# A change to a kernel

A Trainium2 kernel in raw Bass. Each change is traced through the code before it is run; then its result is given, and at the end why.

## The inputs

From the reference program:

~~~python
D_MODEL = 1024
BATCH = 1
SEQ = 512
DEPTH = 2
N_EVEN = (DEPTH + 1) // 2
N_ODD = DEPTH // 2
MIX_WIDTH = D_MODEL
HALF = MIX_WIDTH // 2
ML_HEADS = 4
ML_HD = HALF // ML_HEADS
ML_CHUNK = 64
FOX_HEADS = 8
FOX_HD = HALF // FOX_HEADS
FOX_QBLOCK = 128
SSM_HEADDIM = 64
SSM_HEADS = HALF // SSM_HEADDIM
SSM_GROUPS = 2
SSM_HPG = SSM_HEADS // SSM_GROUPS
SSM_STATE = 128
SSM_CONV = 4
SSM_CHUNK = 128
SSM_CONV_CH = HALF + 2 * SSM_GROUPS * SSM_STATE
POOL_WINDOWS = (2, 4, 8, 16)
POOL_GROUPS = 4
POOL_GW = HALF // POOL_GROUPS
D_FF = 256 * ((8 * D_MODEL // 3 + 255) // 256)
FFN_CONV = 3
EVEN_IN = 4 * HALF + 2 * ML_HEADS + 3 * HALF + FOX_HEADS
ODD_IN = HALF + SSM_CONV_CH + SSM_HEADS + HALF
LN_EPS = 1e-5
ALPHA = (2.0 * DEPTH) ** 0.25
BETA = (8.0 * DEPTH) ** -0.25
DEPTH_2 = 1
GDN_HEADS = 8
GDN_DK = 128
GDN_DV = 128
GDN_CONV = 4
GDN_CHUNK = 64
DSA_HEADS = 8
DSA_KV_HEADS = 2
DSA_DH = 128
IDX_HEADS = 8
IDX_DIM = 64
TOPK_MAX = 256
Q_BLOCK = 128
D_FF_2 = 2816
def setup_inputs(seed=0):
    out = dict(first_inputs(seed))
    for name, value in second_inputs(seed + 1).items():
        if name != "x":
            out[name + "_2"] = value
    return out
def setup_inputs(seed=0):
    import zlib
    import numpy as np
    out = dict(_drawn_inputs(seed))
    spreads = {}
    factors = {'ev_ml_norm': 8.0,
     'od_conv_b': 5.307,
     'od_d_skip': 7.016,
     'od_ssm_norm': 6.774,
     'od_pool_b': 6.859,
     'ffn_conv_b': 4.346,
     'norm1_g_2': 3.493,
     'gdn_norm_g_2': 7.94,
     'idx_k_norm_g_2': 6.529,
     'branch_gate_b_2': 8.0,
     'norm2_g_2': 11.831,
     'ffn_conv_b_2': 11.519,
     'final_g_2': 8.267}
    for name, (base, spread) in spreads.items():
        noise = np.random.default_rng([zlib.crc32(name.encode()), seed]).standard_normal(out[name].shape)
        drawn = base * np.exp(spread * noise) if base else spread * noise
        out[name] = __import__('jax').numpy.asarray(drawn.astype(out[name].dtype))
    for name, factor in factors.items():
        out[name] = (out[name] * factor).astype(out[name].dtype)
    return out
~~~

## The kernel

This version passes the check below. Parts that the changes do not touch are left out, as marked.

~~~python
from contextlib import ExitStack
import numpy as np
import concourse.bass as bass
from concourse import mybir
ALU = mybir.AluOpType
ACT = mybir.ActivationFunctionType
F32 = mybir.dt.float32
BF16 = mybir.dt.bfloat16
F32R = mybir.dt.float32r
AX_X = mybir.AxisListType.X
P = 128
SEQ = 512
TILES = SEQ // P
DM = 1024
DC = DM // P
# ... lines 16 to 25 left out
SLOTS = 6
# ... lines 27 to 29 left out
ML_HEADS, FOX_HEADS, SSM_HEADS, GDN_HEADS, DSA_HEADS, IDX_HEADS = 4, 8, 8, 8, 8, 8
POOL_WINDOWS = (2, 4, 8, 16)
BLOCK = 32
XBC_AT = (0, 1, 2, 3, 4, 6, 5, 7)
# ... lines 34 to 42 left out
FIRST, _u = {}, 0
for _name, _n in RUNS:
    FIRST[_name] = _u
    _u += _n
COUNT = dict(RUNS)
UNITS = _u
COLS = [
# ... lines 50 to 57 left out
for _name, _n in COLS:
    COL[_name] = _c
    _c += _n
NCOL = _c
K_ID, K_MT, K_MQ, K_CNT, K_SEL = 0, P, 2 * P, 3 * P, 3 * P + 64
K_PICK = K_SEL + 8 * P
NCONST = K_PICK + 16
class Counts:
    def __init__(self, marks):
        self.marks, self.n = marks, 0
    def next(self, *key):
        self.n += 1
        if key:
            self.marks[key] = self.n
        return 1
    def mark(self, *key):
        self.marks[key] = self.n
    def find(self, *key):
        return self.marks.get(key, 1)
def build_program(nc, stream, params, brow, poolw, consts, xt, xn, gains, out, marks):
    with ExitStack() as ctx:
        def sb(name, shape, dt=F32):
            return ctx.enter_context(nc.sbuf_tensor(name, shape, dt))
        def sem(name):
            return ctx.enter_context(nc.semaphore(name))
        arena = sb("arena", [P, 62, SEQ])
        with nc.sbuf_tensor("ring", [P, SLOTS, 8 * P], F32) as ring:
# ... lines 85 to 87 left out
        with nc.sbuf_tensor("scratch", [P, 16, SEQ], F32) as scratch:
# ... lines 89 to 91 left out
        par = sb("par", [P, NCOL])
        con = sb("con", [P, NCONST])
        idb = sb("idb", [P, P], BF16)
        mtb = sb("mtb", [P, P], BF16)
        mqb = sb("mqb", [P, P], BF16)
        ones = sb("ones", [P, SEQ])
        inv128 = sb("inv128", [P, P])
        small = sb("small", [P, 256])
        pw = sb("pw", [P, TILES, P])
        bank = [ctx.enter_context(nc.psum_tensor(f"bank{b}", [P, SEQ], F32)) for b in range(8)]
        ident = con[:, K_ID:K_ID + P]
        ident8 = con[0:8, K_ID:K_ID + 8]
        def sel(h, n=8):
            return con[0:n, K_SEL + h * P:K_SEL + (h + 1) * P]
        def pick(k):
            return con[:, K_PICK + 8 - k:K_PICK + 16 - k]
        def col(name, j=0, p0=0, p1=P):
            return par[p0:p1, COL[name] + j:COL[name] + j + 1]
        U, MIX = arena[:, 8:16, :], arena[:, 16:24, :]
        def by_token(c0, n=TILES):
            return arena[:, c0:c0 + 2 * n, :].rearrange("p (t a) n -> p t (a n)", a=2)
        XT, XN, OUT = by_token(0), by_token(24), by_token(24)
        GB = by_token(20, 2)
        def stats(tt, a, b):
# ... lines 116 to 121 stand in the diff
        units_done, whi_done, wlo_done = sem("units_done"), sem("weights_high_done"), sem("weights_low_done")
        tensor_out, scalar_out, vector_out, gpsimd_out = sem("tensor_out"), sem("scalar_out"), sem("vector_out"), sem("gpsimd_out")
        tensor_at, scalar_at, vector_at, gpsimd_at = (Counts(marks.setdefault(n, {})) for n in ("tensor", "scalar", "vector", "gpsimd"))
        SCALAR, VECTOR = (scalar_out, scalar_at), (vector_out, vector_at)
        out_sem = sem("out_sem")
        x_sem = [sem(f"input_loaded{q}") for q in range(4)]
        nloads = 2
        ctx.enter_context(nc.allow_low_precision(reason="0/1 and mask constants"))
        block = ctx.enter_context(nc.Block())
# ... lines 131 to 176 stand in the diff
        RSTD = arena[:, 55, :]
        gate = arena[:, 8:12, :]
        bias_v = arena[:, 20:22, :]
        hid, acc, sg = arena[:, 24:24 + FC, :], arena[:, 46:50, :], arena[:, 50:52, :]
        xbc, ys = arena[:, 24:32, :], arena[:, 32:36, :]
        xv = arena[:, 36:40, :]
        pbuf = [arena[:, 44 + 2 * g:46 + 2 * g, :].rearrange("p a n -> p (a n)") for g in range(6)]
        iq, ikp, dq, dk = arena[:, 24:28, :], arena[:, 28:30, :], arena[:, 30:38, :], arena[:, 38:40, :]
# ... lines 185 to 230 left out
        def bank_of(name, j):
# ... lines 232 to 235 left out
            if name == "z1":
                return bank[6 + j % 2]
            if name in ("small2", "iq", "dq", "dk"):
                return bank[(FIRST[name] - FIRST["small2"] + j) % 4]
            return bank[j % 4 if name[:2] == "up" else (FIRST[name] + j) % 4]
        def moving_bank(name, tt):
            return (1 + tt) % 4 if name == "mv" else 4 + tt
# ... lines 243 to 249 stand in the diff
            return parts_space[layer][1 + which // 2][:, which % 2 * SEQ:(which % 2 + 1) * SEQ]
        ml_order = [(h, j) for h in range(ML_HEADS) for j in range(TILES)]
        ML_STEPS = len(ml_order)
# ... lines 253 to 264 left out
        ml_evacuate = {x // 2 + 1: unit for x in range(2 * ML_SLOTS) for unit, k in ml_pieces[x] if k == DC - 1}
        MO_FIRST, MO_STEP = 2, 7
        mo_pieces = {MO_FIRST + MO_STEP * j + x: [(("mo", j), k) for k in ks] for j in range(4) for x, ks in enumerate(((0, 1), (2,), (3,), (4, 5), (6,), (7,)))}
# ... lines 268 to 281 stand in the diff
        ssm_square = arena[:, 57:61, :]
        Z_STEP = 6
        z_pieces = {Z_STEP * j + x: [(j, k) for k in ks] for j in range(4) for x, ks in enumerate(((0, 1), (2,), (3,), (4, 5), (6,), (7,)))}
# ... lines 285 to 292 left out
        fox_steps = [dict(w=(i + 1) * P, q=fq[64 * e:64 * e + 64, c, i * P:(i + 1) * P], k=fk[64 * e:64 * e + 64, c, 0:(i + 1) * P],
                          more=[(spread_rows(0, 2 * c + e), parts(0, 1)[0:72, 0:(i + 1) * P], 0, (i + 1) * P), (idb[:], mqb[:], i * P, (i + 1) * P)],
                          v=[fv[:, j, 128 * c + 64 * e:128 * c + 64 * e + 64] for j in range(i + 1)], ob=1, oc=i * P, side=slice(64 * e, 64 * e + 64),
                          claim=i == fox_tiles(c)[0], last=i == fox_tiles(c)[-1] and e == 1, o=c, dst=4 + c)
                     for c in range(4) for i in fox_tiles(c) for e in (0, 1)]
        dsa_steps = [dict(w=(i + 1) * P, q=dq[:, h, i * P:(i + 1) * P], k=dk[:, h // 4, 0:(i + 1) * P],
                          mask=madd[:, i, 0:(i + 1) * P] if i else mqb[:],
                          v=[dv[:, j, (h // 4) * P:(h // 4 + 1) * P] for j in range(i + 1)], ob=h % 2, oc=i * P, start=True, stop=True,
                          claim=i == 0, last=i == TILES - 1, o=h, dst=h)
# ... lines 302 to 305 left out
        dsa_evacuate = {n + 1: j for n, done in dsa_pieces.items() for j, k in done if k == DC - 1}
        for n, st in enumerate(fox_steps):
# ... lines 308 to 313 stand in the diff
            def claim(b):
                if b in reader:
                    (semaphore, at), key = reader[b]
                    pe.wait_ge(semaphore, at.find(*key))
            def unit_split(u):
                pe.wait_ge(wlo_done, u + 1)
            def products(out, wcols, xs3, first, last):
                (ah, al), (bh, bl) = wcols, xs3
                nc.tensor.matmul(out, ah, bh, start=first, stop=False)
                nc.tensor.matmul(out, ah, bl, start=False, stop=False)
                return nc.tensor.matmul(out, al, bh, start=False, stop=last)
            def run_units(name, prog, operand=None, after=None, j0=0, middle=None):
                for j in range(j0, COUNT[name]):
# ... lines 327 to 337 left out
                    m.then_inc(units_done, 1)
# ... lines 339 to 430 left out
            def turn(name, tt):
                src = XN if name[:3] == "rms" else XT
# ... lines 433 to 458 left out
            def opening_by_pairs(norm, units):
# ... lines 460 to 468 left out
                for n, (name, j, _, _) in enumerate(units):
# ... lines 470 to 476 left out
                for name, j, prog, key in units:
                    stretch(name, j, 2, 4, 3).then_inc(units_done, 1)
                    reader[int(bank_of(name, j).name[4:])] = (prog, key)
            def ssd():
                z_piece(0, 0)
                z_piece(0, 1)
# ... lines 483 to 496 stand in the diff
                            if st["j"] == 0:
                                pe.wait_ge(scalar_out, scalar_at.find("xbc", 4 + st["h"] // 4))
                                pe.wait_ge(scalar_out, scalar_at.find("xbc", 6 + st["h"] // 4))
                            m = nc.tensor.matmul(bank[b][:, 0:W], st["k"], st["q"], start=True, stop=True)
                            m.then_inc(tensor_out, tensor_at.next("ssd", "s", n))
                            reader[b] = (SCALAR, ("ssd", "kept", st["at"]))
                    for j, k in z_pieces.get(n, ())[:1]:
                        z_piece(j, k)
                    if n % 2 and n >= 5:
                        pair = [(n - 5, ssm_steps[n - 5]), (n - 4, ssm_steps[n - 4])]
                        st = pair[0][1]
                        if st["first"]:
                            claim(st["num"])
                            pe.wait_ge(vector_out, vector_at.find("xp", st["out"]))
                        for k, st in pair:
                            pe.wait_ge(vector_out, vector_at.find("ssd", "p", k))
                        for k, st in pair:
                            m = nc.tensor.matmul(bank[st["num"]][st["side"], st["j"] * P:], st["v"], ssm_p(k), start=st["first"], stop=st["last"])
                        m.then_inc(tensor_out, tensor_at.next("ssd", "pv", n - 4))
                        tensor_at.mark("ssd", "pv", n - 5)
# ... lines 517 to 557 left out
            def attention(name, steps, between=None):
                N = len(steps)
                for n in range(N + 4):
                    if n < N:
                        st, b = steps[n], steps[n]["lb"]
                        claim(b)
                        W = st["w"]
# ... lines 565 to 633 left out
            def mlstm():
                for n in range(ML_SLOTS):
                    if n < ML_STEPS:
                        h, j = ml_order[n]
                        c0, b = j * P, 2 if n % 2 == 0 else 6
# ... lines 639 to 646 left out
                        m.then_inc(tensor_out, tensor_at.next("ml", "e", n))
# ... lines 648 to 650 left out
                        m.then_inc(tensor_out, tensor_at.next("ml", "s", n))
# ... lines 652 to 663 left out
                        m.then_inc(tensor_out, tensor_at.next("ml", "pv", k))
# ... lines 665 to 673 left out
                    m.then_inc(tensor_out, tensor_at.next("ml", "floor", h))
# ... lines 675 to 679 left out
                    nc.tensor.matmul(bank[7][:], ones[:, 0:P], ml_sums(h), start=True, stop=True).then_inc(tensor_out, tensor_at.next("ml", "den", h))
# ... lines 681 to 738 left out
            token_products("out0", out0_part, "ln1_0", tiles=((1, 2, 0), (3,)))
# ... lines 740 to 763 left out
                    m.then_inc(tensor_out, tensor_at.next("xt", c))
# ... lines 765 to 826 left out
            if True:
# ... lines 828 to 889 left out
                for c, g, part in gdn_order:
# ... lines 891 to 899 left out
                    elif part == 1:
                        claim(b)
                        pe.wait_ge(gpsimd_out, gpsimd_at.find("t5", t))
                        at = scores[2 * c + g]
# ... lines 904 to 921 left out
                    elif part == 3:
                        claim(b)
                        pe.wait_ge(vector_out, vector_at.find("t6", t))
                        at = scores[2 * c + g]
                        four(b, lambda hh: at[:, hh, 64:P], lambda hh: t6[:, hh, :], 64, 64).then_inc(tensor_out, tensor_at.next("x6", t))
# ... lines 927 to 933 left out
                        four(b, lambda hh: G["x6"][:, hh, :], lambda hh: u[:, hh, 64:P], 64, 64).then_inc(tensor_out, tensor_at.next("y6", t))
# ... lines 935 to 980 left out
                token_products("out2", out2_part, "rms2", head=4, tiles=((0, 1, 2), (3,)), ahead=((1, 0), (2, 0), (3, 0)))
# ... lines 982 to 984 left out
        def _(act):
            A = nc.scalar.activation
            split = [0]
            def split_units(end):
                for v in range(split[0], min(end, UNITS - 1) + 1):
                    act.wait_ge(ring_sem[v % SLOTS], 16 * (v // SLOTS + 1))
                    A(whi[:, v % SLOTS, :], ring[:, v % SLOTS, :], ACT.Copy).then_inc(whi_done, 1)
                split[0] = max(split[0], end + 1)
# ... lines 993 to 1020 left out
            def double_norm():
# ... lines 1022 to 1037 left out
                def turned(tt, g):
                    act.wait_ge(tensor_out, tensor_at.find("turned", "rms1", tt, g))
                    for c in range(4 * g, 4 * g + 4):
                        src, cs = bank[2 * tt + g][:, (c % 4) * P:(c % 4 + 1) * P], slice(tt * P, (tt + 1) * P)
# ... lines 1042 to 1066 left out
            def token_norm(name, nxt, eps, gain, bias=None):
# ... lines 1068 to 1072 left out
                def turned(tt, g):
                    act.wait_ge(tensor_out, tensor_at.find("turned", nxt, tt, g))
                    for c in range(4 * g, 4 * g + 4):
                        A(U[:, c, tt * P:(tt + 1) * P], bank[2 * tt + g][:, (c % 4) * P:(c % 4 + 1) * P], ACT.Identity, scale=col(gain, c),
                          bias=0.0 if bias is None else col(bias, c)).then_inc(scalar_out, scalar_at.next("x32", nxt, tt, g))
# ... lines 1078 to 1096 left out
            def attention(name, steps, between=None, ahead=None):
                N = len(steps)
                for n in range(N + 4):
# ... lines 1100 to 1107 left out
                    if n < N:
                        st, W = steps[n], steps[n]["w"]
# ... lines 1110 to 1116 left out
            def paired_attention(between):
                N = len(fox_steps)
                for n in range(N + 9):
# ... lines 1120 to 1129 left out
                    if n < N:
                        st, W = fox_steps[n], fox_steps[n]["w"]
# ... lines 1132 to 1143 left out
                        act.wait_ge(tensor_out, tensor_at.find("ml", "e", n))
# ... lines 1145 to 1161 left out
                    act.wait_ge(tensor_out, tensor_at.find("ml", "floor", h))
# ... lines 1163 to 1167 left out
                    act.wait_ge(tensor_out, tensor_at.find("ml", "pv", 4 * h + 3))
# ... lines 1169 to 1177 left out
            def beside_fox(n):
                head_norms(ML_SLOTS + n)
                key_unit(ML_SLOTS + n)
                if n in mo_evacuate:
                    j = mo_evacuate[n]
                    act.wait_ge(units_done, FIRST["mo"] + j + 1)
                    A(gate[:, j, :], bank[7][:], ACT.Exp, bias=small[:, 32 + j:33 + j], scale=-1.0).then_inc(scalar_out, scalar_at.next("read", "mo", j))
# ... lines 1185 to 1188 left out
                if n - 2 in mo_evacuate:
# ... lines 1190 to 1193 left out
                    A(gate[:, j, :], gate[:, j, :], ACT.Exp, scale=-1.0).then_inc(scalar_out, scalar_at.next("mo", "gate", j))
            def mixed_high(k):
                if k == 0:
                    act.wait_ge(units_done, FIRST["mo"] + COUNT["mo"])
                act.wait_ge(*((vector_out, vector_at.find("gated0", k)) if k < 4 else (scalar_out, scalar_at.find("fox", "o", k - 4))))
                A(xhi[:, k, :], MIX[:, k, :], ACT.Copy).then_inc(scalar_out, scalar_at.next("xh", "mix0", k))
            def ssd():
                for n in range(SSM_SLOTS):
                    if n < len(ssm_steps):
                        st, W = ssm_steps[n], SEQ - ssm_steps[n]["j"] * P
# ... lines 1204 to 1213 stand in the diff
                    if n in z_evacuate:
                        j = z_evacuate[n]
                        unit_done("z1", j)
                        A(gate[:, j, :], bank_of("z1", j)[:], ACT.Exp, scale=-1.0).then_inc(scalar_out, scalar_at.next("z1", "exp", j))
                    if n - 1 in z_evacuate:
                        j = z_evacuate[n - 1]
                        act.wait_ge(vector_out, vector_at.find("z1", "one", j))
                        A(gate[:, j, :], gate[:, j, :], ACT.Ln).then_inc(scalar_out, scalar_at.next())
                        act.wait_ge(scalar_out, scalar_at.n)
                        A(gate[:, j, :], gate[:, j, :], ACT.Exp, scale=-1.0).then_inc(scalar_out, scalar_at.next("z1", "gate", j))
# ... lines 1224 to 1232 left out
            def operand_high(k):
                if k == 4:
                    act.wait_ge(units_done, FIRST["z1"] + COUNT["z1"])
# ... lines 1236 to 1298 left out
            if True:
# ... lines 1300 to 1305 left out
                for j in range(8 + 1):
# ... lines 1307 to 1311 left out
                    if j < 8:
                        at = XBC_AT[j]
                        unit_done("xbc", j)
                        A(xbc[:, at, :], bank_of("xbc", j)[:], ACT.Identity, bias=col("xbc_conv", 5 * at + 4), scale=col("xbc_conv", 5 * at + 3)).then_inc(scalar_out, scalar_at.next("xa", j))
                    if j >= 1:
                        at = XBC_AT[j - 1]
# ... lines 1318 to 1353 left out
                def index_relus(first):
                    for n in range(first, first + 4):
                        W = (index_steps[n][0] + 1) * P
# ... lines 1357 to 1469 left out
                        act.wait_ge(tensor_out, tensor_at.find("x6", t))
                        A(G["x6"][64:128, :, :], tile(b)[0:64, :, 0:64], ACT.Copy).then_inc(scalar_out, scalar_at.next("x6", t))
# ... lines 1472 to 1509 left out
            A(OUT[:, TILES - 1, 0:SEQ], OUT[:, TILES - 1, 0:SEQ], ACT.Copy, scale=stats(TILES - 1, 15, 16)).then_inc(scalar_out, scalar_at.next("out", TILES - 1))
        @block.gpsimd
        def _(pool):
            nc.gpsimd.memset(inv128[:], 1.0 / P).then_inc(gpsimd_out, gpsimd_at.next())
            nc.gpsimd.memset(ones[:], 1.0).then_inc(gpsimd_out, gpsimd_at.next("filled"))
# ... lines 1515 to 1518 left out
            def residual(n, name):
                pool.wait_ge(gb_sem, 16 * (n + 1))
                pool.wait_ge(tensor_out, tensor_at.find("turned", name, TILES - 1, 1))
                for tt in range(TILES):
                    for i, op in enumerate((ALU.mult, ALU.add)):
                        for half in (0, 1):
                            h = slice(half * SEQ, (half + 1) * SEQ)
                            if i:
                                pool.wait_ge(gpsimd_out, gpsimd_at.find("gained", name, tt, half))
                            nc.gpsimd.tensor_tensor(XT[:, tt, h], XT[:, tt, h], GB[:, i, h], op).then_inc(gpsimd_out, gpsimd_at.next("gained" if i == 0 else "shifted", name, tt, half))
                gpsimd_at.mark("res", name)
            residual(0, "ln1_0")
            gpsimd_at.mark("stage", "ln2_0")
            pool.wait_ge(tensor_out, tensor_at.find("stage", "ln2_0"))
# ... lines 1533 to 1538 stand in the diff
            pool.wait_ge(tensor_out, tensor_at.find("stage", "rms1"))
            pool.wait_ge(scalar_out, scalar_at.find("stage", "rms1"))
            pool.wait_ge(vector_out, vector_at.find("stage", "rms1"))
# ... lines 1542 to 1544 left out
            for i in range(2 * TILES):
                pool.wait_ge(vector_out, vector_at.find("score", i))
                for b in range(4):
                    q = slice(b * BLOCK, (b + 1) * BLOCK)
# ... lines 1549 to 1604 left out
        def _(dve):
            V = nc.vector
            STT = nc.vector.scalar_tensor_tensor
            split = [0]
            def split_units(end):
                for v in range(split[0], min(end, UNITS - 1) + 1):
                    dve.wait_ge(whi_done, v + 1)
                    V.tensor_tensor(wlo[:, v % SLOTS, :], ring[:, v % SLOTS, :], whi[:, v % SLOTS, :], ALU.subtract).then_inc(wlo_done, 1)
                split[0] = max(split[0], end + 1)
# ... lines 1614 to 1683 left out
            def double_norm(ready):
# ... lines 1685 to 1698 left out
                def layered(tt):
# ... lines 1700 to 1771 left out
                        dve.wait_ge(tensor_out, tensor_at.find("ml", "s", n))
                        if j == 0 and h >= 2:
                            dve.wait_ge(tensor_out, tensor_at.find("ml", "den", h - 2))
                        if n >= 3:
                            dve.wait_ge(tensor_out, tensor_at.find("ml", "pv", n - 3))
                            dve.wait_ge(vector_out, vector_at.n)
                        V.tensor_tensor(ml_p(n), ml_weights(n), bank[3][:, 0:SEQ - j * P], ALU.mult).then_inc(vector_out, vector_at.next("ml", "p", n))
# ... lines 1779 to 1781 left out
                        dve.wait_ge(tensor_out, tensor_at.find("ml", "pv", 4 * h))
                        dve.wait_ge(vector_out, vector_at.n)
                        V.tensor_tensor(total, total, ml_p(n - 2), ALU.add).then_inc(vector_out, vector_at.next("ml", "summed", h))
# ... lines 1785 to 1801 left out
                    dve.wait_ge(tensor_out, tensor_at.find("ml", "den", h))
# ... lines 1803 to 1805 left out
                    V.tensor_tensor(D, bank[7][:], D, ALU.max).then_inc(vector_out, vector_at.next("ml", "den", h))
# ... lines 1807 to 1813 left out
            def mixed_low(k):
                dve.wait_ge(scalar_out, scalar_at.find("xh", "mix0", k))
                V.tensor_tensor(xlo[:, k, :], MIX[:, k, :], xhi[:, k, :], ALU.subtract).then_inc(vector_out, vector_at.next("xl", "mix0", k))
            def beside_fox(n):
# ... lines 1818 to 1821 left out
                for k in operand_at.get(n - 1, ()):
# ... lines 1823 to 1830 left out
                    V.tensor_tensor(MIX[:, j, :], MIX[:, j, :], gate[:, j, :], ALU.mult).then_inc(vector_out, vector_at.next("gated0", j))
            def ssd():
                for n in range(SSM_SLOTS):
                    if n < len(ssm_steps):
                        st = ssm_steps[n]
                        dve.wait_ge(scalar_out, scalar_at.find("ssd", "w", n))
                        dve.wait_ge(scalar_out, scalar_at.find("ssd", "kept", st["at"]))
                        if n >= 8:
                            dve.wait_ge(tensor_out, tensor_at.find("ssd", "pv", n - 8))
                        V.tensor_tensor(ssm_p(n), ssm_weights(n), st["kept"], ALU.mult).then_inc(vector_out, vector_at.next("ssd", "p", n))
                    if n in z_evacuate:
                        j = z_evacuate[n]
                        split_units(FIRST["z1"] + j + AHEAD)
                        dve.wait_ge(scalar_out, scalar_at.find("z1", "exp", j))
                        V.tensor_scalar(gate[:, j, :], gate[:, j, :], 1.0, 1e38, ALU.add, ALU.min).then_inc(vector_out, vector_at.next("z1", "one", j))
                    if n - 2 in z_evacuate:
                        j = z_evacuate[n - 2]
                        dve.wait_ge(scalar_out, scalar_at.find("z1", "gate", j))
                        V.tensor_tensor(gate[:, j, :], gate[:, j, :], bank_of("z1", j)[:], ALU.mult).then_inc(vector_out, vector_at.next("read", "z1", j))
                    if n in pair_done:
                        c = pair_done[n]
                        dve.wait_ge(tensor_out, tensor_at.find("ssd", "pv", 8 * c + 7))
                        STT(ys[:, c, :], xbc[:, c, :], col("d_skip", c), bank[c % 2][:], ALU.mult, ALU.add).then_inc(vector_out, vector_at.next("ssd", "fin", c))
# ... lines 1854 to 1859 left out
                    if n in residual_at:
                        tt, x = residual_at[n]
                        if n == 2:
                            dve.wait_ge(gb_sem, 16 * 2)
                            dve.wait_ge(tensor_out, tensor_at.find("turned", "ln2_0", TILES - 1, 1))
                        if x:
                            dve.wait_ge(vector_out, vector_at.find("scaled", tt))
                            V.tensor_tensor(XT[:, tt, :], XT[:, tt, :], GB[:, 1, :], ALU.add).then_inc(vector_out, vector_at.next("res", "ln2_0"))
                        else:
                            V.tensor_tensor(XT[:, tt, :], XT[:, tt, :], GB[:, 0, :], ALU.mult).then_inc(vector_out, vector_at.next("scaled", tt))
            def operand_low(k):
                dve.wait_ge(scalar_out, scalar_at.find("xh", "mix1", k))
                V.tensor_tensor(xlo[:, k, :], MIX[:, k, :] if k < 4 else pool_out[k - 4], xhi[:, k, :], ALU.subtract).then_inc(vector_out, vector_at.next("xl", "mix1", k))
            def ffn(l):
                up, down, cols = f"up{l}", f"down{l}", f"ffn{l}"
                u0, d0 = FIRST[up], FIRST[down]
                for j in range(2 * FC):
# ... lines 1877 to 1882 left out
                    STT(acc[:, s, 1:], u[:, 0:SEQ - 1], col(cols, 4 * j + 1), acc[:, s, 1:], ALU.mult, ALU.add).then_inc(vector_out, vector_at.next())
                    dve.wait_ge(vector_out, vector_at.n)
                    STT(acc[:, s, 2:], u[:, 0:SEQ - 2], col(cols, 4 * j), acc[:, s, 2:], ALU.mult, ALU.add).then_inc(vector_out, vector_at.next("conv", l, j))
# ... lines 1886 to 1892 left out
            def hidden_low(l, k):
                dve.wait_ge(scalar_out, scalar_at.find("hh", l, k))
                V.tensor_tensor(xlo[:, k % DC, :], hid[:, k, :], xhi[:, k % DC, :], ALU.subtract).then_inc(vector_out, vector_at.next("hl", l, k))
            def clear_parts(layer):
# ... lines 1897 to 1912 stand in the diff
                V.tensor_copy(to[0:n, :], src).then_inc(vector_out, vector_at.next())
                dve.wait_ge(vector_out, vector_at.n)
                V.tensor_tensor(rest, src, to[0:n, :], ALU.subtract).then_inc(vector_out, vector_at.next())
                dve.wait_ge(vector_out, vector_at.n)
                V.tensor_copy(mid, rest).then_inc(vector_out, vector_at.next())
                dve.wait_ge(vector_out, vector_at.n)
                V.tensor_tensor(rest, rest, mid, ALU.subtract).then_inc(vector_out, vector_at.next())
                V.tensor_copy(to[32:32 + n, :], mid).then_inc(vector_out, vector_at.next())
                dve.wait_ge(vector_out, vector_at.n)
                V.tensor_copy(to[64:64 + n, :], rest).then_inc(vector_out, vector_at.next("parts", layer))
            def absolute(name, key):
                dve.wait_ge(scalar_out, scalar_at.find(*key))
                STT(row[57], row[56], -1.0, row[56], ALU.mult, ALU.min).then_inc(vector_out, vector_at.next(name, "abs"))
            split_units(0)
            for k in range(DC):
                dve.wait_ge(x_sem[k // 2], 16)
                dve.wait_ge(scalar_out, scalar_at.find("xh", "x", k))
                V.tensor_tensor(xlo[:, k, :], U[:, k, :], xhi[:, k, :], ALU.subtract).then_inc(vector_out, vector_at.next("xl", "x", k))
# ... lines 1931 to 1935 left out
            STT(row[58], row[56], 0.0, row[57], ALU.min, ALU.subtract).then_inc(vector_out, vector_at.next())
# ... lines 1937 to 1965 left out
            for tt in range(TILES):
# ... lines 1967 to 1974 left out
                STT(by_head, spread, -1.0 / P, by_head, ALU.mult, ALU.add).then_inc(vector_out, vector_at.next("centred", tt))
# ... lines 1976 to 1982 left out
            token_norm("out0", "ln1_0", ALPHA, "layer", lambda: dve.wait_ge(xn_sem, 16))
            vector_at.mark("stage", "ln1_0")
            ffn(0)
            token_norm("down0", "ln2_0", ALPHA, "layer", lambda: dve.wait_ge(gpsimd_out, gpsimd_at.find("res", "ln1_0")))
            vector_at.mark("stage", "ln2_0")
            if True:
                split_units(FIRST["pool"] + 2)
                absolute("gate1", ("read", "small1", 0))
                dve.wait_ge(scalar_out, scalar_at.find("gate1", "ln"))
                STT(row[58], row[56], 0.0, row[57], ALU.max, ALU.add).then_inc(vector_out, vector_at.next())
                dve.wait_ge(vector_out, vector_at.n)
                dve.wait_ge(scalar_out, scalar_at.find("ea1"))
                V.tensor_scalar(row[59][0:72, :], row[58][0:72, :], small[0:72, 208:209], -1.0, ALU.mult, ALU.mult).then_inc(vector_out, vector_at.next())
                split_units(FIRST["pool"] + AHEAD)
# ... lines 1997 to 2009 stand in the diff
                    cur, s, n = u, 1, 0
                    while s < w:
# ... lines 2012 to 2015 left out
                    out = U[:, 4 + g, :]
                    STT(out, cur[:, 16:16 + SEQ], 1.0 / w, u[:, 16:16 + SEQ], ALU.mult, ALU.subtract).then_inc(vector_out, vector_at.next())
                    V.tensor_tensor(small[:, 64 + 16 * g:80 + 16 * g], cur[:, 16:32], con[:, K_CNT + 16 * g:K_CNT + 16 * g + 16], ALU.mult).then_inc(vector_out, vector_at.next())
                    dve.wait_ge(vector_out, vector_at.n)
                    V.tensor_tensor(out[:, 0:16], small[:, 64 + 16 * g:80 + 16 * g], u[:, 16:32], ALU.subtract).then_inc(vector_out, vector_at.next("pooled", g))
                def scaled_values(c):
                    dve.wait_ge(tensor_out, tensor_at.find("xt", c))
# ... lines 2023 to 2025 left out
                for j in range(8):
                    at = XBC_AT[j]
# ... lines 2028 to 2030 left out
                    if j == 2:
                        dve.wait_ge(tensor_out, tensor_at.find("gate1", "cols"))
                        V.tensor_copy(small[:, 0:32], bank[4][:, 0:32]).then_inc(vector_out, vector_at.next())
                        V.tensor_scalar(small[:, 32:64], bank[4][:, 32:64], -1.0, None, ALU.mult).then_inc(vector_out, vector_at.next("gate1", "cols"))
# ... lines 2035 to 2082 left out
                src = bank[4][:, 0:160].rearrange("p (c x) -> p c x", c=TILES)[:, :, 0:8]
                V.tensor_scalar(small[:, 160:192].rearrange("p (c x) -> p c x", c=TILES), src, -1.0, None, ALU.mult).then_inc(vector_out, vector_at.next("gate2", "cols"))
                dve.wait_ge(vector_out, vector_at.n)
                src = bank[4][:, 0:160].rearrange("p (c x) -> p c x", c=TILES)[:, :, 8:16]
# ... lines 2087 to 2132 left out
            if True:
# ... lines 2134 to 2143 left out
                for j in range(24):
# ... lines 2145 to 2154 left out
                    at = gqkv_at[j]
# ... lines 2156 to 2280 left out
                token_norm("out2", "rms2", 1.0, "root", lambda: dve.wait_ge(xn_sem, 32))
# ... lines 2282 to 2284 left out
def lay_out(inp):
# ... lines 2286 to 2296 left out
    def rows(parts, shape):
# ... lines 2298 to 2323 left out
    for at in XBC_AT:
# ... lines 2325 to 2337 left out
    stream = np.ascontiguousarray(np.stack(units))
# ... lines 2339 to 2361 left out
    put("g_dt_bias", rows([f["gdn_dt_bias_2"][0]], ())); put("g_a_log", rows([f["gdn_a_log_2"][0]], ()))
# ... lines 2363 to 2366 left out
    params = np.ascontiguousarray(np.stack([v for n, _ in COLS for v in cols[n]], 1))
    con = np.zeros((P, NCONST), np.float32)
    i = np.arange(P)
    con[:, K_ID:K_ID + P] = np.eye(P)
    con[:, K_MT:K_MT + P] = np.where(i[None, :] >= i[:, None], 0.0, NEG)
    con[:, K_MQ:K_MQ + P] = np.where(i[None, :] <= i[:, None], 0.0, NEG)
    for g, w in enumerate(POOL_WINDOWS):
        con[:, K_CNT + 16 * g:K_CNT + 16 * g + 16] = 1.0 / np.minimum(np.arange(16) + 1, w)
    con[:, K_PICK + 8] = 1.0
    for h in range(8):
        for part in (0, 32, 64):
            con[part + h, K_SEL + h * P:K_SEL + (h + 1) * P] = 1.0
    xn = np.ascontiguousarray(f["x"][0].reshape(TILES, P, DM).transpose(1, 0, 2))
    gains = np.ascontiguousarray(np.stack([np.stack([f["ln1_g"][0], f["ln1_b"][0]]), np.stack([f["ln2_g"][0], f["ln2_b"][0]]), np.stack([f["ln1_g"][1], f["ln1_b"][1]]),
                                           np.stack([f["ln2_g"][1], f["ln2_b"][1]]), np.stack([f["final_g_2"]] * 2)]))
    xt = np.ascontiguousarray(f["x"][0].T.reshape(DC, P, SEQ).transpose(1, 0, 2))
    brow = np.ascontiguousarray(np.concatenate([eb[2], eb[8]])[None])
    poolw = np.ascontiguousarray(f["od_pool_w"][0].transpose(1, 0, 2))
    return {"stream": stream, "params": params, "brow": brow, "poolw": poolw, "consts": con, "xt": xt, "xn": xn, "gains": gains}
def kernel(**inputs):
# ... lines 2387 to 2390 left out
    for _ in range(2):
# ... lines 2392 to 2398 left out
~~~

## The check

Each version is built for the chip and then run in the instruction-level simulator with its race detector on. The run must end, and the outputs must be finite and agree with the reference within bounds. A version can fail by a data race, a semaphore race, a deadlock, NaN or inf, wrong values, a read of memory that it has not written, or a refusal by the build. The simulator fills memory that was never written with NaN and refuses most reads of bytes that still belong to an earlier tile.

## Change 1, to the kernel above

~~~diff
--- before.py
+++ after.py
@@ -116,6 +116,9 @@
             return small[:, 20 * tt + a:20 * tt + b]
         kept = nc.dram_tensor("kept", (P, 8, SEQ), F32, kind="Internal").ap()
         kept_sem = sem("residual_kept")
+        step_rows = nc.dram_tensor("step_rows", (TILES * SSM_HEADS // 2, 2, SEQ), F32, kind="Internal").ap()
+        step_rows_sem = sem("step_rows_kept")
+        step_sem = [sem(f"step_rows_spread{x}") for x in range(3)]
         in_sem, par_sem, pw_sem = sem("constants_loaded"), sem("parameters_loaded"), sem("pool_weights_loaded")
         ring_sem = [sem(f"ring_loaded{s}") for s in range(SLOTS)]
         xn_sem, gb_sem = sem("tokens_loaded"), sem("gains_loaded")
@@ -131,46 +134,6 @@
         gains_at = {FIRST["out0"] + 6: (0, vector_out, vector_at, ("xl", "mix0", DC - 1)), FIRST["down0"]: (1, gpsimd_out, gpsimd_at, ("res", "ln1_0")),
                     FIRST["up1"] + 4: (2, vector_out, vector_at, ("res", "ln2_0")), FIRST["down1"]: (3, gpsimd_out, gpsimd_at, ("res", "ln1_1")),
                     FIRST["down2"]: (4, vector_out, vector_at, ("xl", "mix2", TILES - 1))}
-        @block.sync
-        def _(sp):
-            sp.dma_start(ring[:, 0, :], stream[0]).then_inc(ring_sem[0], 16)
-            for q in range(4):
-                sp.dma_start(U[:, 2 * q:2 * q + 2, :], xt[:, 2 * q:2 * q + 2, :]).then_inc(x_sem[q], 16)
-            sp.dma_start(ring[:, 1, :], stream[1]).then_inc(ring_sem[1], 16)
-            sp.dma_start(par[:], params).then_inc(par_sem, 16)
-            for s in (2, 3):
-                sp.dma_start(ring[:, s, :], stream[s]).then_inc(ring_sem[s], 16)
-            sp.dma_start(con[:], consts).then_inc(in_sem, 16)
-            sp.dma_start(arena[:, 20:22, :], brow.rearrange("a (c n) -> a c n", c=2).to_broadcast([P, 2, SEQ])).then_inc(in_sem, 16)
-            for s in range(4, SLOTS):
-                sp.dma_start(ring[:, s, :], stream[s]).then_inc(ring_sem[s], 16)
-            sp.dma_start(pw[:], poolw).then_inc(pw_sem, 16)
-            for u in range(SLOTS, UNITS):
-                if u == FIRST["out0"]:
-                    sp.wait_ge(tensor_out, tensor_at.find("ml", "den", ML_HEADS - 1))
-                    sp.dma_start(XT, xn).then_inc(xn_sem, 16)
-                if u == FIRST["dq"]:
-                    sp.wait_ge(vector_out, vector_at.find("layered", TILES - 1))
-                    sp.dma_start(kept, arena[:, 0:8, :]).then_inc(kept_sem, 16)
-                if u == FIRST["out2"] + SLOTS:
-                    sp.wait_ge(kept_sem, 16)
-                    sp.wait_ge(tensor_out, tensor_at.find("x6", (TILES - 1, 1)))
-                    sp.dma_start(arena[:, 0:8, :], kept).then_inc(xn_sem, 16)
-                if u in gains_at:
-                    n, semaphore, at, key = gains_at[u]
-                    sp.wait_ge(semaphore, at.find(*key))
-                    sp.dma_start(GB, gains[n:n + 1].to_broadcast([P, 2, DM])).then_inc(gb_sem, 16)
-                sp.wait_ge(units_done, u - SLOTS + 1)
-                sp.dma_start(ring[:, u % SLOTS, :], stream[u]).then_inc(ring_sem[u % SLOTS], 16)
-            for tt in range(TILES - 1):
-                sp.wait_ge(vector_out, vector_at.find("out", tt))
-                sp.dma_start(out[tt * P:(tt + 1) * P, :], OUT[:, tt, :]).then_inc(out_sem, 16)
-            last = slice((TILES - 1) * P, TILES * P)
-            sp.wait_ge(scalar_out, scalar_at.find("out", TILES - 1))
-            sp.dma_start(out[last, 0:SEQ], OUT[:, TILES - 1, 0:SEQ]).then_inc(out_sem, 16)
-            sp.wait_ge(vector_out, vector_at.find("out", TILES - 1))
-            sp.dma_start(out[last, SEQ:DM], OUT[:, TILES - 1, SEQ:DM]).then_inc(out_sem, 16)
-            sp.wait_ge(out_sem, 16 * (TILES + 1))
         mq, mk, mv = arena[:, 24:28, :], arena[:, 28:32, :], arena[:, 32:36, :]
         fq, fk, fv = arena[:, 36:40, :], arena[:, 40:44, :], arena[:, 48:52, :]
         row = {j: arena[:, c, :] for j, c in {56: 16, 57: 17, 58: 18, 65: 19, 59: 56, 60: 57, 61: 58, 62: 59, 63: 60, 64: 61}.items()}
@@ -243,7 +206,7 @@
         def tile(b):
             return bank[b][:, :].rearrange("p (h n) -> p h n", h=4)
         l2_spread = {13 + i: [2 * i, 2 * i + 1] for i in range(4)}
-        parts_space = {layer: [arena[:, c, :].bitcast(BF16) for c in chunks] for layer, chunks in ((0, (12, 13, 14)), (1, (61, 19, 55)), (2, (54, 55, 53)))}
+        parts_space = {layer: [arena[:, c, :].bitcast(BF16) for c in chunks] for layer, chunks in ((0, (12, 13, 14)), (2, (54, 55, 53)))}
         def spread_rows(layer, h):
             return parts_space[layer][0][0:72, h * P:(h + 1) * P]
         def parts(layer, which):
@@ -268,14 +231,18 @@
         fox_splits = {3: FIRST["mo"] + 2, 8: FIRST["mo"] + 3, 13: FIRST["out0"], 17: FIRST["out0"] + 1, 20: FIRST["out0"] + 2, 24: FIRST["out0"] + 3, 27: FIRST["out0"] + 4}
         operand_at = {30: (0,), 31: (1,), 32: (2, 4), 33: (5, 3), 34: (6,)}
         mo_evacuate = {MO_FIRST + MO_STEP * j + 6: j for j in range(4)}
-        ssm_steps = [dict(h=h, j=j, sel=spread_rows(1, h), rows=parts(1, j)[0:72, j * P:], bias=small[:, 32 + j * 8 + h:33 + j * 8 + h], k=xbc[:, 4 + h // 4, j * P:(j + 1) * P],
+        ssm_steps = [dict(h=h, j=j, bias=small[:, 32 + j * 8 + h:33 + j * 8 + h], k=xbc[:, 4 + h // 4, j * P:(j + 1) * P],
                           q=xbc[:, 6 + h // 4, j * P:], v=xv[:, j, 64 * h:64 * h + 64], num=h // 2 % 2, first=j == 0, side=slice(64 * (h % 2), 64 * (h % 2) + 64),
                           kept=arena[:, (50 if h < 4 else 12) + j, 0:SEQ - j * P], fresh=h % 4 == 0, at=(h // 4, j),
                           last=j == TILES - 1, out=h // 2)
                      for c in range(SSM_HEADS // 2) for j in range(TILES) for h in (2 * c, 2 * c + 1)]
         SSM_SLOTS = len(ssm_steps) + 5
+        step_rows_at = {3: (0, 1, 2), 6: (3, 4, 5), 7: (6, 7, 8), 8: (9, 10, 11), 9: (12, 13, 14), 10: (15,)}
+        def step_pair(m):
+            first, stride = ((44, 1), (46, 9), (19, 42))[m % 3]
+            return arena[:, first:first + stride + 1:stride, 0:SEQ - ssm_steps[2 * m]["j"] * P]
         def ssm_weights(n):
-            return arena[:, 44 + n % 3, 0:SEQ - ssm_steps[n]["j"] * P]
+            return step_pair(n // 2)[:, n % 2, :]
         def ssm_p(n):
             return arena[:, (40, 41, 42, 43, 47, 48, 49, 54)[n % 8], 0:SEQ - ssm_steps[n]["j"] * P]
         pool_out = [arena[:, c, :] for c in (56, 16, 17, 18)]
@@ -308,6 +275,59 @@
             st["ps"], st["ts"], st["lb"] = arena[:, 24 + n % 8, :], arena[:, (44, 45, 46, 47, 52, 53)[n % 6], :], (2, 3, 4, 0)[n % 4]
         for n, st in enumerate(dsa_steps):
             st["ps"], st["ts"], st["lb"] = arena[:, 48 + n % 4, :], arena[:, 52 + n % 3, :], 2 + n % 3
+        @block.sync
+        def _(sp):
+            sp.dma_start(ring[:, 0, :], stream[0]).then_inc(ring_sem[0], 16)
+            for q in range(4):
+                sp.dma_start(U[:, 2 * q:2 * q + 2, :], xt[:, 2 * q:2 * q + 2, :]).then_inc(x_sem[q], 16)
+            sp.dma_start(ring[:, 1, :], stream[1]).then_inc(ring_sem[1], 16)
+            sp.dma_start(par[:], params).then_inc(par_sem, 16)
+            for s in (2, 3):
+                sp.dma_start(ring[:, s, :], stream[s]).then_inc(ring_sem[s], 16)
+            sp.dma_start(con[:], consts).then_inc(in_sem, 16)
+            sp.dma_start(arena[:, 20:22, :], brow.rearrange("a (c n) -> a c n", c=2).to_broadcast([P, 2, SEQ])).then_inc(in_sem, 16)
+            for s in range(4, SLOTS):
+                sp.dma_start(ring[:, s, :], stream[s]).then_inc(ring_sem[s], 16)
+            sp.dma_start(pw[:], poolw).then_inc(pw_sem, 16)
+            for u in range(SLOTS, UNITS):
+                if u == FIRST["xbc"] + SLOTS:
+                    sp.wait_ge(vector_out, vector_at.find("gate1", "rows"))
+                    for j in range(TILES):
+                        sp.dma_start(step_rows[4 * j:4 * j + 4].rearrange("c e n -> (c e) n")[:, j * P:], row[60 + j][0:8, j * P:]).then_inc(step_rows_sem, 16)
+                if u == FIRST["z1"] + 3:
+                    sp.wait_ge(step_rows_sem, 16 * TILES)
+                    sp.wait_ge(vector_out, vector_at.find("pooled", 3))
+                for m in step_rows_at.get(u - FIRST["z1"], ()):
+                    if m >= 3:
+                        sp.wait_ge(vector_out, vector_at.find("ssd", "p", 2 * m - 5))
+                    st = ssm_steps[2 * m]
+                    j, c = st["j"], st["h"] // 2
+                    sp.dma_start(step_pair(m), step_rows[4 * j + c:4 * j + c + 1, :, j * P:].to_broadcast([P, 2, SEQ - j * P])).then_inc(step_sem[m % 3], 16)
+                if u == FIRST["out0"]:
+                    sp.wait_ge(tensor_out, tensor_at.find("ml", "den", ML_HEADS - 1))
+                    sp.dma_start(XT, xn).then_inc(xn_sem, 16)
+                if u == FIRST["dq"]:
+                    sp.wait_ge(vector_out, vector_at.find("layered", TILES - 1))
+                    sp.dma_start(kept, arena[:, 0:8, :]).then_inc(kept_sem, 16)
+                if u == FIRST["out2"] + SLOTS:
+                    sp.wait_ge(kept_sem, 16)
+                    sp.wait_ge(tensor_out, tensor_at.find("x6", (TILES - 1, 1)))
+                    sp.dma_start(arena[:, 0:8, :], kept).then_inc(xn_sem, 16)
+                if u in gains_at:
+                    n, semaphore, at, key = gains_at[u]
+                    sp.wait_ge(semaphore, at.find(*key))
+                    sp.dma_start(GB, gains[n:n + 1].to_broadcast([P, 2, DM])).then_inc(gb_sem, 16)
+                sp.wait_ge(units_done, u - SLOTS + 1)
+                sp.dma_start(ring[:, u % SLOTS, :], stream[u]).then_inc(ring_sem[u % SLOTS], 16)
+            for tt in range(TILES - 1):
+                sp.wait_ge(vector_out, vector_at.find("out", tt))
+                sp.dma_start(out[tt * P:(tt + 1) * P, :], OUT[:, tt, :]).then_inc(out_sem, 16)
+            last = slice((TILES - 1) * P, TILES * P)
+            sp.wait_ge(scalar_out, scalar_at.find("out", TILES - 1))
+            sp.dma_start(out[last, 0:SEQ], OUT[:, TILES - 1, 0:SEQ]).then_inc(out_sem, 16)
+            sp.wait_ge(vector_out, vector_at.find("out", TILES - 1))
+            sp.dma_start(out[last, SEQ:DM], OUT[:, TILES - 1, SEQ:DM]).then_inc(out_sem, 16)
+            sp.wait_ge(out_sem, 16 * (TILES + 1))
         @block.tensor
         def _(pe):
             reader = {}
@@ -483,14 +503,7 @@
                 for n in range(SSM_SLOTS):
                     if n < len(ssm_steps):
                         st = ssm_steps[n]
-                        W, b = SEQ - st["j"] * P, 2 + n % 2
-                        if n == 0:
-                            pe.wait_ge(vector_out, vector_at.find("parts", 1))
-                        claim(b)
-                        nc.tensor.matmul(bank[b][:, 0:W], st["sel"], st["rows"], start=True, stop=False)
-                        m = nc.tensor.matmul(bank[b][:, 0:P], idb[:], mtb[:], start=False, stop=True)
-                        m.then_inc(tensor_out, tensor_at.next("ssd", "e", n))
-                        reader[b] = (SCALAR, ("ssd", "w", n))
+                        W = SEQ - st["j"] * P
                         if st["fresh"]:
                             b = 4 + n // 2 % 2
                             claim(b)
@@ -1204,10 +1217,9 @@
                         if n == 0:
                             act.wait_ge(vector_out, vector_at.find("gate1", "cols"))
                             act.wait_ge(vector_out, vector_at.find("pooled", 3))
-                        act.wait_ge(tensor_out, tensor_at.find("ssd", "e", n))
-                        if n >= 3:
-                            act.wait_ge(vector_out, vector_at.find("ssd", "p", n - 3))
-                        A(ssm_weights(n), bank[2 + n % 2][:, 0:W], ACT.Exp, bias=st["bias"]).then_inc(scalar_out, scalar_at.next("ssd", "w", n))
+                        if n % 2 == 0:
+                            act.wait_ge(gpsimd_out, gpsimd_at.find("causal", n // 2))
+                        A(ssm_weights(n), ssm_weights(n), ACT.Exp, bias=st["bias"]).then_inc(scalar_out, scalar_at.next("ssd", "w", n))
                         if st["fresh"]:
                             act.wait_ge(tensor_out, tensor_at.find("ssd", "s", n))
                             A(st["kept"], bank[4 + n // 2 % 2][:, 0:W], ACT.Copy).then_inc(scalar_out, scalar_at.next("ssd", "kept", st["at"]))
@@ -1533,6 +1545,12 @@
             pool.wait_ge(scalar_out, scalar_at.find("stage", "ln2_0"))
             pool.wait_ge(vector_out, vector_at.find("stage", "ln2_0"))
             nc.gpsimd.memset(arena[:, 44:56, :].rearrange("p (g a) n -> p g (a n)", a=2)[:, :, 0:16], 0.0).then_inc(gpsimd_out, gpsimd_at.next("pads1"))
+            pool.wait_ge(in_sem, 16 * nloads)
+            for m in range(len(ssm_steps) // 2):
+                pool.wait_ge(step_sem[m % 3], 16 * (m // 3 + 1))
+                diagonal = step_pair(m)[:, :, 0:P]
+                causal = con[:, K_MT:K_MT + P].rearrange("p (a n) -> p a n", a=1).to_broadcast([P, 2, P])
+                nc.gpsimd.tensor_tensor(diagonal, diagonal, causal, ALU.add).then_inc(gpsimd_out, gpsimd_at.next("causal", m))
             residual(2, "ln1_1")
             for st in ("ln2_1", "rms1"):
                 gpsimd_at.mark("stage", st)
@@ -1897,16 +1915,6 @@
                 V.tensor_copy(parts_space[layer][0], con[:, K_SEL:K_SEL + 8 * P]).then_inc(vector_out, vector_at.next())
                 for space in parts_space[layer][1:]:
                     V.memset(space, 0.0).then_inc(vector_out, vector_at.next())
-            def split_copies(layer, which, src, c0, rest):
-                to, src, rest = parts(layer, which)[:, c0:], src[0:72, c0:], rest[0:72, c0:]
-                dve.wait_ge(vector_out, vector_at.n)
-                V.tensor_copy(to[0:72, :], src).then_inc(vector_out, vector_at.next())
-                dve.wait_ge(vector_out, vector_at.n)
-                for n, left in ((40, src), (8, rest)):
-                    V.tensor_tensor(rest[0:n, :], left[0:n, :], to[0:n, :], ALU.subtract).then_inc(vector_out, vector_at.next())
-                    dve.wait_ge(vector_out, vector_at.n)
-                    V.tensor_copy(to[0:n, :], rest[0:n, :]).then_inc(vector_out, vector_at.next("parts", layer))
-                    dve.wait_ge(vector_out, vector_at.n)
             def split_rows(layer, which, src, n, c0, rest, mid):
                 to, src, rest, mid = parts(layer, which)[:, c0:], src[0:n, c0:], rest[0:n, c0:], mid[0:n, c0:SEQ]
                 dve.wait_ge(vector_out, vector_at.n)
@@ -1997,13 +2005,10 @@
                 V.tensor_tensor(small[:, 212:216], par[:, COL["pool_b"]:COL["pool_b"] + 4], par[:, COL["pool_s"]:COL["pool_s"] + 4], ALU.mult).then_inc(vector_out, vector_at.next("pool_shift"))
                 dve.wait_ge(vector_out, vector_at.n)
                 for j in range(TILES):
-                    V.tensor_tensor_scan(row[60 + j][0:72, j * P:], ones[0:72, j * P:], row[59][0:72, j * P:], 0.0, ALU.mult, ALU.add).then_inc(vector_out, vector_at.next())
+                    V.tensor_tensor_scan(row[60 + j][0:8, j * P:], ones[0:8, j * P:], row[59][0:8, j * P:], 0.0, ALU.mult, ALU.add).then_inc(vector_out, vector_at.next())
                     split_units(FIRST["pool"] + j + AHEAD)
                 vector_at.mark("gate1", "rows")
-                clear_parts(1)
-                for j in range(TILES):
-                    split_copies(1, j, row[60 + j], j * P, arena[:, 32, :])
-                    split_units(FIRST["xbc"] + j)
+                split_units(FIRST["xbc"] + TILES - 1)
                 def pooled(g):
                     w, u = POOL_WINDOWS[g], pbuf[g]
                     dve.wait_ge(scalar_out, scalar_at.find("read", "pool", g))
~~~

### Trace

1. Hunks in order.
- Hunk 1 adds DRAM `step_rows` (16, 2, 512), the semaphore `step_rows_sem` and three `step_sem`.
- Hunk 2 and the later `@block.sync` hunk move the SP program below the step tables and add row stores and broadcast loads.
- `parts_space` loses layer 1 (chunks 61, 19, 55).
- `ssm_steps` loses `sel` and `rows`; `step_pair(m)` takes chunk pairs of the arena, and `ssm_weights(n)` is half a pair.
- Tensor `ssd` loses the two "e" matmuls on banks 2 and 3, their claim and their `reader` entries.
- Scalar `ssd` does Exp in place after ("causal", n//2).
- GpSimd adds the mask to 16 diagonals.
- Vector drops `split_copies`, `clear_parts(1)` and the "parts" 1 marks; the scans cover 8 partitions.

2. Indices. `first:first + stride + 1:stride` gives 44:46:1 = chunks 44, 45; 46:56:9 = 46, 55; 19:62:42 = 19, 61. The arena has 62 chunks, so 61 is in bounds. Steps run c, then j, then two heads, so m = 4c + j. For m=0: c=0, j=0, W=512. For m=7: c=1, j=3, W=128. For m=15: c=3, j=3, W=128, chunks 44 and 45. The steps 2m and 2m+1 share j, so `[:, n % 2, :]` has the W that `kept` has.

3. The DRAM layout. The store for j writes `step_rows[4 * j:4 * j + 4]` viewed as (c e), eight rows matching partitions 0:8, columns from j*P. The load reads row 4j+c, both e, columns from j*P. For m=7 that is row 13, columns 384:512, heads 2 and 3. Head 2c+e lands in half e, and step 2m+e has that head. Every column read was stored. DMA after DMA: the Trainium skill's DMA page says a queue does not order them, only the completion count does. `sp.wait_ge(step_rows_sem, 16 * TILES)` waits for 64, the full total of four stores, before m=0 is issued.

4. Are the rows final when stored? `vector_at.mark("gate1", "rows")` follows the fourth scan, and `split_units` increments `wlo_done` only, so the mark is the fourth scan's count. SP waits for it. Chunks 57 to 60 are later `ssm_square`. A write there after the first pair follows p(0..), which follows w, causal, `step_sem` and so the 64 on `step_rows_sem`; the reads are over. The scans now leave partitions 8 to 71 unwritten. The column transposes that consume the rows are left out; `ident8` and 8 columns per tile fit 0:8, but the line is unseen.

5. Are the six chunks free at m=0? Chunks 44, 45, 46, 55 lie in `pbuf` (44 to 55). SP waits `("pooled", 3)`, issued after all pool arithmetic on Vector, and the count needs every earlier increment. The GpSimd pad memset is earlier, read by that arithmetic. Chunks 19 and 61 were the removed layer's parts. `ssm_p` uses 40 to 43, 47, 48, 49, 54; `kept` uses 50 to 53 and 12 to 15. Disjoint from the pairs. Later users are `MIX[3]` (19) and `RSTD` (55); the last uses are p(29) in 19/61 and p(27) in 46/55, both before pair 3 finishes at pv(31). Their writers are left out, but head pair 3 and the norm cannot precede that sum.

6. Reuse of a slot. For m=3: `find("ssd", "p", 2 * m - 5)` is p(1), the last reader of pair 0. For m=8: p(11), the end of pair 5. For m=15: p(25), the end of pair 12. Tensor reads only `ssm_p`. Scalar's old wait on p(n-3) went with the old rotation; the new route is p, SP, DMA, `step_sem`, causal, Exp. The chain is whole.

7. Could one `step_sem` be met by two DMAs in flight? Load m+3 is issued after p(2m+1), which needed causal(m), which waited for load m's 16. At most one is in flight per semaphore, and 16*(m//3+1) counts exactly: m=15 asks for 96 on slot 0, whose loads are 0, 3, 6, 9, 12, 15. Six loads, 96.

8. GpSimd. The op reads SBUF only, fp32, [P, 2, 128] with the mask broadcast over the middle dim; no PSUM operand. `pool.wait_ge(in_sem, 16 * nloads)` is 32, both constant loads. `K_MT` has partition s, column t, zero for t >= s: the mask formerly supplied by `mtb`. Successive masks touch different pairs, and a pair's next mask follows a fresh DMA, so the Q7 cores' lack of a mutual barrier does not bite. Scalar waits on even n and the odd step is covered by the same count; off-diagonal columns were DMA-written before it.

9. Arithmetic. Old: bank = row of head h plus mask on the first 128 columns, then Exp with `bias`. New: the same sum in fp32 without the bf16 split, same bias. Values agree.

10. Tensor neighbours. `W` is still set for the fresh matmul, and `b` is set inside `if st["fresh"]`. Banks 2 and 3 are untouched in `ssd`, so their earlier `reader` entries stay valid for the next claim. The dropped "parts" wait protected only the removed operands; xbc has its own two waits, and v has `("xp", ...)`. Any left-out `find("ssd", "e", ...)` would default to 1, but none is printed.

11. Does SP stall its own producers? At `xbc + 6` units to xbc+5 are issued; Vector reaches the rows after `split_units(FIRST["pool"] + 3 + AHEAD)`, met for AHEAD up to 6 if pool's four units precede xbc. At z1+3, units to z1+2 are issued and pooled(3) is awaited; the calls of `pooled` and their splits are left out. Were the last xbc split xbc+7+AHEAD, AHEAD = 3 gives z1+2, just enough. `FIRST["pool"] + 2` before `+ AHEAD`, and old xbc splits to +3, suit 3, though that is not proof.

12. The later SP waits. At z1+6, p(1), p(3), p(5) need pairs 0 to 2, issued at z1+3. At z1+7, p(11) needs pair 5, issued at z1+6; Vector has passed at most the first z evacuation, whose split wants z1+AHEAD, within z1+6. At z1+8, p(17): z1+1+AHEAD within z1+7. At z1+10, p(25): z1+3+AHEAD within z1+9. No cycle for AHEAD up to 6.

13. Weighing. Names used by the moved SP block are defined above it, and the residual on GpSimd comes after the masks without feeding them. No fault was met. The riskiest new access is the broadcast DMA into pool scratch and reused pairs, closed by `sp.wait_ge(vector_out, vector_at.find("pooled", 3))` and by the p(2m-5) wait. What stays open is the unseen placement of `pooled(3)` against splits, a possible deadlock. The forecast is a pass.

Verdict before the run: it passes the check (chance of passing: 82 in 100).

### Result

The version passed the check. It also gave the right result on a Trainium2 chip.

## Why change 1 passed

A near version produced NaN or inf:

~~~text
NonfiniteError: dt.float32@arena_set+23552:[[31744, 128], [1, 512]]_acted has 564 nonfinite elements, 0.860595703125%
~~~

From that version to this one (the hunks that bear on the fault; 2 others are left out):

~~~diff
--- before.py
+++ after.py
@@ -1220,5 +1219,5 @@
                             act.wait_ge(vector_out, vector_at.find("pooled", 3))
                         if n % 2 == 0:
-                            act.wait_ge(step_sem[n // 2 % 3], 16 * (n // 6 + 1))
+                            act.wait_ge(gpsimd_out, gpsimd_at.find("causal", n // 2))
                         A(ssm_weights(n), ssm_weights(n), ACT.Exp, bias=st["bias"]).then_inc(scalar_out, scalar_at.next("ssd", "w", n))
                         if st["fresh"]:
@@ -1547,8 +1546,10 @@
             pool.wait_ge(vector_out, vector_at.find("stage", "ln2_0"))
             nc.gpsimd.memset(arena[:, 44:56, :].rearrange("p (g a) n -> p g (a n)", a=2)[:, :, 0:16], 0.0).then_inc(gpsimd_out, gpsimd_at.next("pads1"))
-            for st in ssm_steps:
-                if st["fresh"]:
-                    pool.wait_ge(scalar_out, scalar_at.find("ssd", "kept", st["at"]))
-                    nc.gpsimd.tensor_tensor(st["kept"][:, 0:P], st["kept"][:, 0:P], con[:, K_KEEP:K_KEEP + P], ALU.mult).then_inc(gpsimd_out, gpsimd_at.next("causal", st["at"]))
+            pool.wait_ge(in_sem, 16 * nloads)
+            for m in range(len(ssm_steps) // 2):
+                pool.wait_ge(step_sem[m % 3], 16 * (m // 3 + 1))
+                diagonal = step_pair(m)[:, :, 0:P]
+                causal = con[:, K_MT:K_MT + P].rearrange("p (a n) -> p a n", a=1).to_broadcast([P, 2, P])
+                nc.gpsimd.tensor_tensor(diagonal, diagonal, causal, ALU.add).then_inc(gpsimd_out, gpsimd_at.next("causal", m))
             residual(2, "ln1_1")
             for st in ("ln2_1", "rms1"):
@@ -1852,8 +1853,8 @@
                         st = ssm_steps[n]
                         dve.wait_ge(scalar_out, scalar_at.find("ssd", "w", n))
-                        dve.wait_ge(gpsimd_out, gpsimd_at.find("causal", st["at"]))
+                        dve.wait_ge(scalar_out, scalar_at.find("ssd", "kept", st["at"]))
                         if n >= 8:
                             dve.wait_ge(tensor_out, tensor_at.find("ssd", "pv", n - 8))
-                        STT(ssm_p(n), ssm_weights(n), 1.0, st["kept"], ALU.min, ALU.mult).then_inc(vector_out, vector_at.next("ssd", "p", n))
+                        V.tensor_tensor(ssm_p(n), ssm_weights(n), st["kept"], ALU.mult).then_inc(vector_out, vector_at.next("ssd", "p", n))
                     if n in z_evacuate:
                         j = z_evacuate[n]
~~~

The change could most easily have broken at the Exp. An unmasked diagonal block holds entries with column below partition, where row plus bias may be a large positive number. The passing code adds `K_MT`, which lays `NEG` on those entries, before Scalar's Exp: Pool waits for the pair's load, adds `causal`, and Scalar waits `gpsimd_at.find("causal", n // 2)`.

The near version had Scalar wait on `step_sem` only, so it took the Exp of the unmasked block. It cut the damage later, with `ALU.min` 1.0 in the Vector op and a multiply of `kept` by `K_KEEP`, whose values are not printed. Offset 23552 is 46 times 512, and the access is 512 wide. Among the step pairs, chunk 46 at width 512 belongs only to m=4; `acc` and fox's `ts` use that chunk too, but no printed hunk touches them. So the instruction is the Exp of step n=8 (head 2, j=0), named by its output. Of 65536 elements 564 are nonfinite, which is the printed percentage. The message does not give positions, but adding `K_MT` before the Exp changes only entries with column below partition, and the version that does so passes: the nonfinite entries are overflows there.

The deciding rule comes from the check: nonfinite on the way fails, even where a later `ALU.min` might clip it. What the near version does on a chip is not shown. The changed version's own right result on a chip is stated.

The trace in hindsight. Steps 8 and 9 decided it: mask and row are summed before the Exp, and the causal wait orders it. Neither says that an unmasked Exp could overflow, so the real risk was closed without being named; step 13 ranks another access as riskiest.

Step 11 is false: "Vector reaches the rows after `split_units(FIRST["pool"] + 3 + AHEAD)`". That split follows the fourth scan and adds nothing to `vector_out`, so the last split before the awaited count is the j=2 one, pool+2+AHEAD; the bound is 7, not 6.

Step 5's list of later users is not complete: `acc` takes chunk 46 in the next `ffn`, which comes after the norm, so no harm follows.

Steps 11 and 12 rest on left-out values (`AHEAD`, `z_evacuate`, the calls of `pooled`), and step 4 on an unseen transpose. The pass settles the deadlock and unwritten-partition doubts for the simulator.

To carry over. When a change moves a causal mask relative to an Exp whose unmasked entries could overflow, check that the mask is added and awaited before the Exp, since a later min or multiply leaves a nonfinite intermediate that this check refuses.
